# A change to a kernel

A Trainium2 kernel in Tile for eight cores. Each change is traced through the code before it is run; then its result is given, and at the end why.

## The inputs

From the reference program:

~~~python
D_MODEL = 1024
BATCH = 1
SEQ = 256
DEPTH = 2
GRID_W = 64
CTX_LEN = 256
EPS = 1e-6
GLA_HEADS = 4
GLA_DV = D_MODEL // 2 // GLA_HEADS
GLA_DK = GLA_DV // 2
GLA_RANK = 16
GLA_NORMALIZER = 16.0
GLA_CHUNK = 64
CONV_CH = D_MODEL // 2
CONV_WIDTH = 31
ATT_HEAD_DIM = 128
ATT_HEADS = D_MODEL // ATT_HEAD_DIM
ATT_KV_HEADS = max(1, ATT_HEADS // 4)
ATT_BLOCK = 128
ROPE_THETA = 10000.0
MOE_GROUPS = 4
MOE_EXPERTS_PER_GROUP = 4
MOE_EXPERTS = MOE_GROUPS * MOE_EXPERTS_PER_GROUP
MOE_TOP_K = 2
MOE_HIDDEN = D_MODEL // 2
N_EVEN = (DEPTH + 1) // 2
N_ODD = DEPTH // 2
EVEN_SPLITS = [GLA_HEADS * GLA_DK, GLA_HEADS * GLA_DK, GLA_HEADS * GLA_DV, GLA_HEADS * GLA_DV,
               GLA_RANK, GLA_RANK, CONV_CH, CONV_CH]
EVEN_IN = int(sum(EVEN_SPLITS))
EVEN_MIX = GLA_HEADS * GLA_DV + CONV_CH
ODD_IN = (ATT_HEADS + 2 * ATT_KV_HEADS) * ATT_HEAD_DIM
ODD_MIX = ATT_HEADS * ATT_HEAD_DIM
kernel_name = "hybrid_gla_conv_gqa_hmoe_dit"
~~~

The reference program's inputs, by name, type and shape, before any split over the cores:

~~~text
x: bfloat16 [1, 256, 1024]
c: bfloat16 [1, 1024]
ctx: bfloat16 [1, 256, 1024]
c_ctx: bfloat16 [1024]
ada_w: bfloat16 [2, 1024, 6144]
ada_b: bfloat16 [2, 6144]
even_w_in: bfloat16 [1, 1024, 2592]
even_dec_w_f: bfloat16 [1, 16, 256]
even_dec_b_f: bfloat16 [1, 256]
even_dec_w_b: bfloat16 [1, 16, 256]
even_dec_b_b: bfloat16 [1, 256]
even_gla_norm_g: bfloat16 [1, 128]
even_conv_w: bfloat16 [1, 31, 1, 512]
even_conv_b: bfloat16 [1, 512]
even_conv_norm_g: bfloat16 [1, 512]
even_conv_norm_b: bfloat16 [1, 512]
even_w_out: bfloat16 [1, 1024, 1024]
odd_w_in: bfloat16 [1, 1024, 1536]
odd_q_norm_g: bfloat16 [1, 128]
odd_k_norm_g: bfloat16 [1, 128]
odd_w_out: bfloat16 [1, 1024, 1024]
moe_w_group: bfloat16 [2, 1024, 4]
moe_b_group: bfloat16 [2, 4]
moe_w_router: bfloat16 [2, 1024, 4, 4]
moe_b_router: bfloat16 [2, 4, 4]
moe_w_gate: bfloat16 [2, 16, 1024, 512]
moe_w_up: bfloat16 [2, 16, 1024, 512]
moe_w_down: bfloat16 [2, 16, 512, 1024]
final_norm_g: bfloat16 [1024]
~~~

## The kernel

This version passes the check below. Parts that the changes do not touch are left out, as marked.

~~~python
from concourse import mybir
import concourse.bass as bass
import numpy as np
from contextlib import ExitStack
import ml_dtypes
G = [list(range(8))]
A = mybir.AluOpType
F = mybir.ActivationFunctionType
X = mybir.AxisListType.X
bf = mybir.dt.bfloat16
f32 = mybir.dt.float32
hf = mybir.dt.float16
ALL = ("core_a", "core_b", "hbm")
HD = ("core_a", "core_b")
EPS = 1e-6
def dump(nc, name, ap):
    pass
def input_shard_spec():
    return {
        "c": (None, ALL),
        "c_ctx": (ALL,),
        "ada_w": (None, ALL, None),
        "even_dec_w_f": (None, None, HD),
        "even_dec_b_f": (None, HD),
        "even_dec_w_b": (None, None, HD),
        "even_dec_b_b": (None, HD),
        "even_conv_w": (None, None, None, ALL),
        "even_conv_b": (None, ALL),
        "moe_w_gate": (None, ALL, None, None),
        "moe_w_up": (None, ALL, None, None),
        "moe_w_down": (None, ALL, None, None),
    }
def consts():
    i = np.arange(128)
    ident = np.eye(128)
    same = (i[:, None] // 64) == (i[None, :] // 64)
    mf = same & (i[:, None] <= i[None, :])
    mb = same & (i[:, None] >= i[None, :])
    bo = [3, 2, 1, 0, 7, 6, 5, 4]
    sel = np.zeros((128, 4, 2, 8))
    for t in range(4):
        for h in range(2):
            c = 2 * t + h
            sel[h * 64:(h + 1) * 64, t, 0, c] = 1
            sel[h * 64:(h + 1) * 64, t, 1, bo.index(c)] = 1
    ones = np.ones((128, 128))
    rk = 1.0 * (i[:, None] < i[None, :]) - 1000.0 * np.eye(128)
    b32 = (i[:, None] // 32) == (i[None, :] // 32)
    return np.concatenate([ident, mf, mb, ones, sel.reshape(128, 64), b32, rk], axis=1).astype(ml_dtypes.bfloat16)
def rope_table():
    t = np.arange(256)
    inv = 10000.0 ** (-np.arange(32) / 32.0)
    ang = np.concatenate([(t // 64)[:, None] * inv, (t % 64)[:, None] * inv], axis=1)
    cos2 = np.repeat(np.cos(ang), 2, axis=1)
    s = np.sin(ang)
    sin2 = np.stack([-s, s], axis=-1).reshape(256, 128)
    return np.concatenate([cos2, sin2], axis=1).astype(np.float32)
def kernel(tc, ins, outs):
    nc = tc.nc
    V, S, P, T = nc.vector, nc.scalar, nc.gpsimd, nc.tensor
# ... lines 61 to 63 left out
    with tc.sbuf_pool(name="sb", bufs=1) as sb, tc.psum_pool(name="ps", bufs=1) as psp, ExitStack() as stack:
        early = stack.enter_context(tc.sbuf_pool(name="early", bufs=1))
        cur = [early]
        def st(shape, dt=bf, name=None):
            return cur[0].tile(shape, dt, name=name)
        def pt_(shape, dt=bf, name=None):
            return sb.tile(shape, dt, name=name)
        def ps32(name="p"):
            return psp.tile([128, 512], f32, name=name, tag="bank", bufs=8)
        def psbf(name="pt", dt=bf):
            return psp.tile([128, 1024], dt, name=name, tag="bank", bufs=8)
        S.preload_act_table_set("natural_log_exp_and_others")
        cst = pt_([128, 832], name="cst")
        cdram = nc.inline_tensor(consts(), name="cst")
        c_sb = st([128, 2], name="c_sb")
        adaw = st([128, 6144], name="adaw")
        xin = st([128, 4, 1024], name="xin")
        nc.sync.dma_start(out=c_sb[:, 0:1], in_=ins["c_ctx"][:].rearrange("(p o) -> p o", o=1))
        nc.scalar.dma_start(out=c_sb[:, 1:2], in_=ins["c"][0].rearrange("(p o) -> p o", o=1))
        nc.sync.dma_start(out=adaw[:, 0:2048], in_=ins["ada_w"][0, :, 0:2048])
        nc.scalar.dma_start(out=xin[:, 0:2], in_=ins["ctx"][0].rearrange("(t p) d -> p t d", p=128))
        nc.sync.dma_start(out=xin[:, 2:4], in_=ins["x"][0].rearrange("(t p) d -> p t d", p=128))
        ident = cst[:, 0:128]
        mskf = cst[:, 128:256]
        mskb = cst[:, 256:384]
        ones = cst[:, 384:512]
        sel = cst[:, 512:576].rearrange("p (t d s) -> p t d s", t=4, d=2)
        b32 = cst[:, 576:704]
        rkm = cst[:, 704:832]
        win = ins["even_w_in"][0]
        wv = st([128, 8, 64], name="wv")
        wvz = st([128, 8, 192], hf, name="wvz")
        wz = st([128, 8, 32], name="wz")
        wq = st([128, 8, 128], name="wq")
        wk = st([128, 8, 128], name="wk")
        wrc = st([128, 8, 3, 64], name="wrc")
        def wsl(dst, start, n, eng):
            eng.dma_start(out=dst, in_=win[:, bass.ds(start, n)].rearrange("(k p) n -> p k n", p=128))
        nc.scalar.dma_start(out=cst[:], in_=cdram[:, :])
        vr = st([128, 128], name="vr")
        P.memset(vr[:], 0.0)
        nc.sync.dma_start(out=vr[0:96, :], in_=ins["ada_b"][:, :].flatten().rearrange("(r f) -> r f", f=128))
        wsl(wz[:], 1536, 32, nc.sync)
        dwb = st([32, 128], name="dwb")
        P.memset(dwb[:], 0.0)
        nc.scalar.dma_start(out=dwb[0:16, 0:64], in_=ins["even_dec_w_f"][0])
        nc.scalar.dma_start(out=dwb[16:32, 64:128], in_=ins["even_dec_w_b"][0])
        wsl(wv[:], 512 + 64 * pid, 64, nc.sync)
        wsl(wk[:, :, 0:64], 256 + 64 * hd, 64, nc.sync)
        wsl(wq[:, :, 0:64], 64 * hd, 64, nc.sync)
        decb = st([1, 128], name="decb")
        nc.scalar.dma_start(out=decb[:, 0:64], in_=ins["even_dec_b_f"][:, :])
        nc.scalar.dma_start(out=decb[:, 64:128], in_=ins["even_dec_b_b"][:, :])
        wsl(wrc[:, :, 1, :], 1568 + 64 * pid, 64, nc.sync)
        wsl(wrc[:, :, 2, :], 2080 + 64 * pid, 64, nc.sync)
        wsl(wrc[:, :, 0, :], 1024 + 64 * pid, 64, nc.sync)
        nc.sync.dma_start(out=vr[98:99, 0:64], in_=ins["even_conv_b"][:, :])
        nc.sync.dma_start(out=vr[98:99, 64:128], in_=ins["even_conv_b"][:, :])
        nc.sync.dma_start(out=vr[107:115, :], in_=ins["final_norm_g"][:].rearrange("(r f) -> r f", f=128))
        cw = st([31, 128], name="cw")
        nc.sync.dma_start(out=cw[:, 0:64], in_=ins["even_conv_w"][0, :, 0, :])
        nc.sync.dma_start(out=cw[:, 64:128], in_=ins["even_conv_w"][0, :, 0, :])
        bulk = []
        def big(o, i):
            d = nc.sync.dma_start(out=o, in_=i)
            if len(bulk) >= 2:
                tc.add_manual_dep(d.ins, bulk[-2].ins.name, mybir.DependencyInfo(mybir.DependencyClass.Sync, mybir.DependencyReason.DATA), reason="bulk loads")
            bulk.append(d)
        big(adaw[:, 2048:4096], ins["ada_w"][0, :, 2048:4096])
        big(adaw[:, 4096:6144], ins["ada_w"][0, :, 4096:6144])
        xo = st([64, 1024], name="xo")
        nc.sync.dma_start(out=xo[0:32, :], in_=ins["ctx"][0, bass.ds(pid * 32, 32), :])
        nc.sync.dma_start(out=xo[32:64, :], in_=ins["x"][0, bass.ds(pid * 32, 32), :])
        v4 = st([128, 3, 4], name="v4")
        nc.sync.dma_start(out=v4[:, 1, :], in_=ins["even_conv_norm_g"][0].rearrange("(q j) -> q j", j=4))
        nc.sync.dma_start(out=v4[:, 2, :], in_=ins["even_conv_norm_b"][0].rearrange("(q j) -> q j", j=4))
        for r in range(4):
            nc.sync.dma_start(out=v4[32 * r:32 * r + 32, 0, :], in_=ins["even_gla_norm_g"][0].rearrange("(q j) -> q j", j=4))
        wout = pt_([128, 2, 4, 1024], name="wout")
        for h in range(2):
            for j in range(2):
                big(wout[:, h, 2 * j:2 * j + 2], ins["even_w_out"][0].rearrange("(h q j) n -> q h j n", h=2, j=4)[:, h, 2 * j:2 * j + 2])
        rw = pt_([128, 2, 8, 20], name="rw")
        rb = pt_([1, 2, 20], name="rb")
        for l in range(2):
            nc.sync.dma_start(out=rw[:, l, :, 0:4], in_=ins["moe_w_group"][l].rearrange("(k p) n -> p k n", p=128))
# ... lines 150 to 152 left out
        def down_weights(l, wd):
            for h in range(2):
                for e in range(2):
                    big(wd[:, e, 2 * h:2 * h + 2], ins["moe_w_down"][l, e].rearrange("(k p) n -> p k n", p=128)[:, 2 * h:2 * h + 2])
        def moe_weights(l, mk):
            wg = mk([128, 2, 8, 512], name="wg%d" % l)
            wu = mk([128, 2, 8, 512], name="wu%d" % l)
            for e in range(2):
                for h in range(2):
                    ks = slice(4 * h, 4 * h + 4)
                    big(wg[:, e, ks], ins["moe_w_gate"][l, e].rearrange("(k p) n -> p k n", p=128)[:, ks])
                    big(wu[:, e, ks], ins["moe_w_up"][l, e].rearrange("(k p) n -> p k n", p=128)[:, ks])
            return wg, wu
        mw0 = moe_weights(0, pt_)
        wd = pt_([128, 2, 4, 1024], name="wd")
        down_weights(0, wd)
        owin = pt_([128, 8, 1536], name="owin")
        for k in range(0, 8, 2):
            big(owin[:, k:k + 2], ins["odd_w_in"][0].rearrange("(k p) n -> p k n", p=128)[:, k:k + 2])
        ropet = nc.inline_tensor(rope_table(), name="ropet")
        rope = pt_([128, 256], f32, name="rope")
        V.memset(rope[0:32, 0:128], 1.0)
        V.memset(rope[0:32, 128:256], 0.0)
        for j in range(1, 4):
            nc.sync.dma_start(out=rope[32 * j:32 * j + 32, :], in_=ropet[bass.ds(pid * 32, 32), :])
        gqk = pt_([128, 128], name="gqk")
        nc.sync.dma_start(out=gqk[0:64, :], in_=ins["odd_k_norm_g"][:, :].broadcast_to([64, 128]))
        nc.sync.dma_start(out=gqk[64:128, :], in_=ins["odd_q_norm_g"][:, :].broadcast_to([64, 128]))
        iot = pt_([128, 64], f32, name="iot")
        iotd = nc.inline_tensor(np.tile(np.arange(64, dtype=np.float32) - 1000.0, (128, 1)), name="iotd")
        nc.sync.dma_start(out=iot[:], in_=iotd[:, :])
        eps = pt_([128, 1], f32, name="eps")
        V.memset(eps[:], EPS)
        onef = pt_([1, 128], f32, name="onef")
        V.memset(onef[:], 1.0)
        identh = pt_([128, 128], hf, name="identh")
        V.tensor_copy(identh[:], ident)
        def act(o, i, f, **kw):
            return S.activation(o, i, f, **kw)
        def tt(o, a, b, op, eng=None):
            return (eng or V).tensor_tensor(o, a, b, op)
        def rstd_from(dst, src, scale):
            act(dst, src, F.Ln, scale=scale, bias=eps[0:dst.shape[0], :])
            act(dst, dst, F.Exp, scale=-0.5)
        def log_sigmoid(o, i, tmp):
            act(tmp, i, F.Abs)
            act(tmp, tmp, F.Exp, scale=-1.0)
            act(tmp, tmp, F.Ln, bias=1.0)
            V.scalar_tensor_tensor(o, i, 0.0, tmp, A.min, A.subtract)
        def sigmoid(o, i):
            log_sigmoid(o, i, o)
            act(o, o, F.Exp)
        def collective(dst, srcs, kind, pat, dsts=None, **kw):
            with tc.collective(replica_groups=G, shared_outs=[dst], sems=1) as cc:
                (r,) = cc.sems
                inc = 0
                for d, s_ in zip(dsts or [dst], srcs):
                    inc += cc.remote_dma_broadcast_einops(d, s_, remote_sem=r, **{kind: pat}, **kw)
                cc.wait_inc(r, inc, acquire=[dst])
        pv = psbf()
        T.transpose(pv[:, 0:128], vr[:], ident)
        vrT = pt_([128, 128], f32, name="vrT")
        V.tensor_copy(vrT[:], pv[:, 0:128])
        adab = vrT[:, 0:96].rearrange("p (l j) -> p l j", l=2)
        convb, fng = vrT[:, 98:99], vrT[:, 107:115]
        v4f = pt_([128, 3, 4], f32, name="v4f")
        V.tensor_copy(v4f[:], v4[:])
        glag, cng, cnb = v4f[:, 0, :], v4f[:, 1, :], v4f[:, 2, :]
        pv2 = psbf()
        T.transpose(pv2[:, 0:31], cw[:], ident[0:31, 0:31])
        cwT = st([128, 31], f32, name="cwT")
        V.tensor_copy(cwT[:], pv2[:, 0:31])
        diag = st([128, 31, 128], name="diag")
        th = st([128, 2], f32, name="th")
        act(th[:], c_sb[:], F.Exp, scale=-1.0)
        sc_ = st([128, 2], hf, name="silc")
        V.tensor_scalar(th[:], th[:], 1.0, None, A.add)
        V.reciprocal(th[:], th[:])
        tt(sc_[:], th[:], c_sb[:], A.mult)
        def mod_part(pieces, name):
            n = sum(b - a for _, a, b in pieces)
            pm = ps32()
            j = 0
            for l, a, b in pieces:
                for q in range(a, b):
                    T.matmul(pm[:, 2 * j:2 * j + 2], lhsT=adaw[:, 128 * q:128 * q + 128], rhs=sc_[:], start=True, stop=True)
                    j += 1
            ms = st([128, 2 * n], f32, name=name + "s")
            V.tensor_copy(ms[:], pm[:, 0:2 * n])
            mg = st([128, 8, 2 * n], f32, name=name + "g")
            collective(mg[:], [ms[:]], "repeat", "R p f -> S p R f")
            mr = pt_([128, n, 2], f32, name=name)
            V.tensor_reduce(mr[:].rearrange("p n c -> p (n c)"), mg[:].rearrange("p r f -> p f r"), X, A.add)
            j = 0
            for l, a, b in pieces:
                tt(mr[:, j:j + b - a, :], mr[:, j:j + b - a, :], adab[:, l, a:b].unsqueeze(2).broadcast_to([128, b - a, 2]), A.add)
                j += b - a
            return mr
        m0 = mod_part([(0, 0, 16)], "m0")
        V.tensor_scalar(m0[:, 8:16, :], m0[:, 8:16, :], 1.0, None, A.add)
        ss = st([128, 4], f32, name="ss")
        h0 = st([128, 8, 512], hf, name="h0")
        xn = xin[:].bitcast(hf)
        for t in (0, 2):
            act(h0[:, 0:2].rearrange("p a b -> p (a b)"), xin[:, t], F.Square, accum_out=ss[:, t:t + 1])
        for t in (1, 3):
            V.scalar_tensor_tensor(h0[:, 2:4].rearrange("p a b -> p (a b)"), xin[:, t], 1.0, xin[:, t], A.mult, A.mult, accum_out=ss[:, t:t + 1])
        rs = st([128, 4], f32, name="rs")
        rstd_from(rs[:], ss[:], 1.0 / 1024)
        for t in range(4):
            V.tensor_scalar(xn[:, t], xin[:, t], rs[:, t:t + 1], None, A.mult)
        for k in range(8):
            pt = psbf(dt=hf)
            for t in range(4):
                T.transpose(pt[:, 128 * t:128 * t + 128], xn[:, t, 128 * k:128 * k + 128], identh[:])
            act(h0[:, k, 0:256], pt[:, 0:256], F.Identity, scale=m0[:, 8 + k, 0:1], bias=m0[:, k, 0:1])
            V.tensor_scalar(h0[:, k, 256:512], pt[:, 256:512], m0[:, 8 + k, 1:2], m0[:, k, 1:2], A.mult, A.add)
        dump(nc, "h0", h0[:])
        xT = pt_([128, 8, 64], f32, name="xT")
        pt = psbf()
        for k in range(8):
            T.transpose(pt[:, 64 * k:64 * k + 64], xo[:, 128 * k:128 * k + 128], ident[0:64, 0:64])
        V.tensor_copy(xT[:].rearrange("p k t -> p (k t)"), pt[:, 0:512])
        pz = psbf()
        for k in range(8):
            T.transpose(pz[0:32, 128 * k:128 * k + 128], wz[:, k, :], ident)
        wzT = st([32, 8, 128], name="wzT")
        V.tensor_copy(wzT[:].rearrange("p k f -> p (k f)"), pz[0:32, :])
        for w2 in range(2):
            pw = ps32()
            for k in range(4):
                T.matmul(pw[:, 128 * k:128 * k + 128], lhsT=wzT[:, 4 * w2 + k, :], rhs=dwb[:], start=True, stop=True)
            V.tensor_copy(wvz[:, 4 * w2:4 * w2 + 4, 64:192], pw[:].rearrange("p (k f) -> p k f", k=4))
        P.tensor_copy(wvz[:, :, 0:64], wv[:])
        P.tensor_copy(wk[:, :, 64:128], wk[:, :, 0:64])
        P.tensor_copy(wq[:, :, 64:128], wq[:, :, 0:64])
        vt = st([128, 4, 64], hf, name="vt")
        zsb = st([128, 4, 128], f32, name="zsb")
        for j in range(2):
            pvz = ps32()
            for tt_ in range(2):
                t = 2 * j + tt_
                o = 192 * tt_
                for k in range(8):
                    T.matmul(pvz[:, o:o + 192], lhsT=h0[:, k, 128 * t:128 * t + 128], rhs=wvz[:, k, :], start=(k == 0), stop=False)
                T.matmul(pvz[:, o + 64:o + 192], lhsT=ones[0:1, :], rhs=decb[:], start=False, stop=True)
            pr = pvz[:, 0:384].rearrange("p (t f) -> p t f", t=2)
            V.tensor_copy(zsb[:, 2 * j:2 * j + 2, :], pr[:, :, 64:192])
            S.copy(vt[:, 2 * j:2 * j + 2, :], pr[:, :, 0:64])
        zf = zsb[:].rearrange("p t f -> p (t f)")
        az = st([128, 512], f32, name="az")
        la = st([128, 4, 128], hf, name="la")
        log_sigmoid(la[:].rearrange("p t f -> p (t f)"), zf, az[:])
        pA = ps32()
        for t in range(4):
            T.matmul(pA[0:64, 128 * t:128 * t + 128], lhsT=la[:, t, 0:64], rhs=mskf, start=True, stop=True)
            T.matmul(pA[64:128, 128 * t:128 * t + 128], lhsT=la[:, t, 64:128], rhs=mskb, start=True, stop=True)
        pL = ps32()
        for t in range(4):
# ... lines 312 to 315 left out
        eL = st([128, 8], f32, name="eL")
        act(Ep[:], pA[:], F.Exp, scale=1.0 / 16)
        act(En[:], pA[:], F.Exp, scale=-1.0 / 16)
        act(eL[:], pL[:, 0:8], F.Exp, scale=1.0 / 16)
        pk = ps32()
        for k in range(8):
            T.matmul(pk[:], lhsT=wk[:, k, :], rhs=h0[:, k, :], start=(k == 0), stop=(k == 7))
        pq = ps32()
        for k in range(8):
            T.matmul(pq[:], lhsT=wq[:, k, :], rhs=h0[:, k, :], start=(k == 0), stop=(k == 7))
        kt = st([128, 512], name="kt")
        qt = st([128, 512], name="qt")
        tt(kt[:], pk[:], En[:], A.mult)
        V.scalar_tensor_tensor(qt[:], pq[:], 0.125, Ep[:], A.mult, A.mult)
        for t in range(31):
            V.tensor_scalar(diag[:, t, :], ident, cwT[:, t:t + 1], None, A.mult)
        prj = []
        for w in range(3):
            pp = ps32()
            for k in range(8):
                T.matmul(pp[0:64, 0:256], lhsT=wrc[:, k, w, :], rhs=h0[:, k, 0:256], start=(k == 0), stop=(k == 7))
                T.matmul(pp[64:128, 0:256], lhsT=wrc[:, k, w, :], rhs=h0[:, k, 256:512], start=(k == 0), stop=(k == 7))
            prj.append(pp)
        pr_, pca, pcg = prj
# ... lines 340 to 350 left out
        for t in range(4):
            c = slice(128 * t, 128 * t + 128)
            T.matmul(patf[:, c], lhsT=kt[0:64, c], rhs=qt[0:64, c], start=True, stop=True)
            T.matmul(patb[:, c], lhsT=kt[64:128, c], rhs=qt[64:128, c], start=True, stop=True)
        atf = st([128, 4, 128], hf, name="atf")
        atb = st([128, 4, 128], hf, name="atb")
        P.memset(atf[:], 0.0)
        P.memset(atb[:], 0.0)
        imsk = st([128, 2, 128], mybir.dt.uint16, name="imsk")
        V.tensor_copy(imsk[:].rearrange("p a b -> p (a b)"), cst[:, 128:384])
        V.copy_predicated(atf[:], imsk[:, 0:1, :].broadcast_to([128, 4, 128]), patf[:].rearrange("p (t f) -> p t f", t=4))
        V.copy_predicated(atb[:], imsk[:, 1:2, :].broadcast_to([128, 4, 128]), patb[:].rearrange("p (t f) -> p t f", t=4))
        pkt = psbf()
        for t in range(4):
            T.transpose(pkt[:, 128 * t:128 * t + 128], kt[:, 128 * t:128 * t + 128], ident)
        ktt = st([128, 4, 128], name="ktt")
        V.tensor_copy(ktt[:].rearrange("p t f -> p (t f)"), pkt[:, 0:512])
        pU = [ps32(), ps32()]
        for t in range(4):
            for h in range(2):
                rr = slice(64 * h, 64 * h + 64)
                T.matmul(pU[h][:, 64 * t:64 * t + 64], lhsT=ktt[rr, t, :], rhs=vt[rr, t, :], start=True, stop=True)
        Us = st([128, 8, 64], f32, name="Us")
        for h in range(2):
# ... lines 375 to 377 left out
            for t in range(4):
                c = 2 * t + h
                s_ = 3 - c if c < 4 else 11 - c
                S.copy(Us[64:128, s_, :], pu[64:128, t, :])
        Ts = st([128, 8, 64], f32, name="Ts")
        Ss = st([128, 8, 64], hf, name="Ss")
# ... lines 384 to 392 left out
        for r in range(2):
            rr = slice(64 * r, 64 * r + 64)
            for i in range(2):
                t = 2 * r + i
                c = slice(128 * i, 128 * i + 128)
                T.matmul(po[rr, c], lhsT=vt[:, t, :], rhs=atf[:, t, :], start=True, stop=False)
                T.matmul(po[rr, c], lhsT=vt[:, t, :], rhs=atb[:, t, :], start=False, stop=False)
                for h in range(2):
                    ch = 2 * t + h
                    T.matmul(po[rr, 128 * i + 64 * h:128 * i + 64 * h + 64], lhsT=Ss[:, ch, :], rhs=qt[:, 64 * ch:64 * ch + 64],
                             start=False, stop=(h == 1))
        osb = st([128, 8, 32], hf, name="osb")
        V.tensor_copy(osb[:].rearrange("p s t -> p (s t)"), po[:, 0:256])
        dump(nc, "osb", osb[:])
        pc = ps32()
        for t in range(31):
            T.matmul(pc[:, 0:256], lhsT=diag[:, t, :], rhs=u[:, t:t + 256], start=(t == 0), stop=(t == 30))
        cv = st([128, 8, 32], hf, name="cv")
        act(cv[:].rearrange("p s t -> p (s t)"), pc[:, 0:256], F.Identity, bias=convb)
        dump(nc, "cv", cv[:])
        dump(nc, "rg", rg[:])
        def mod_mm(l, a, b, name):
            pm = ps32()
            for j, q in enumerate(range(a, b)):
                T.matmul(pm[:, 2 * j:2 * j + 2], lhsT=adaw[:, 128 * q:128 * q + 128], rhs=sc_[:], start=True, stop=True)
            ms = pt_([128, 2 * (b - a)], f32, name=name + "s")
            V.tensor_copy(ms[:], pm[:, 0:2 * (b - a)])
            return ms
        def mod_ag(ms, l, a, b, name, plus1):
            n = b - a
            mg = cur[0].tile([128, 8, 2 * n], f32, name=name + "g")
            collective(mg[:], [ms[:]], "repeat", "R p f -> S p R f")
            mr = pt_([128, n, 2], f32, name=name)
            V.tensor_reduce(mr[:].rearrange("p n c -> p (n c)"), mg[:].rearrange("p r f -> p f r"), X, A.add)
            tt(mr[:], mr[:], adab[:, l, a:b].unsqueeze(2).broadcast_to([128, n, 2]), A.add)
            for q in plus1:
                V.tensor_scalar(mr[:, 8 * q:8 * q + 8, :], mr[:, 8 * q:8 * q + 8, :], 1.0, None, A.add)
            return mr
        def to_owner(src, name):
            d = pt_([128, 4, 64], hf, name=name)
            collective(d[:], [src[0:64], src[64:128]], "rearrange", "R (p j) S f -> S (R p) j f",
                       dsts=[d[:, :, 0:32], d[:, :, 32:64]], sizes={"j": 4}, strict_dest=False)
            return d
# ... lines 436 to 445 left out
        def bc32(a):
            return a.unsqueeze(3).broadcast_to([128, a.shape[1], a.shape[2], 32])
        def v4d(a):
            return a.rearrange("p k (c t) -> p k c t", t=32)
# ... lines 450 to 510 left out
        def add_mod(xold, parts, g, sc, name):
# ... lines 512 to 515 left out
            for k0, k1, y in parts:
                ks = slice(k0, k1)
                tt(v4d(xn_[:, ks]), y.rearrange("p (k c t) -> p k c t", k=k1 - k0, t=32), bc32(g[:, ks]), A.mult)
                tt(xn_[:, ks], xn_[:, ks], xold[:, ks], A.add)
                act(sq[:, ks], xn_[:, ks], F.Square)
            for k0, k1, y in parts:
                ks = slice(k0, k1)
                if sc is not None:
                    tt(v4d(am[:, ks]), v4d(xn_[:, ks]), bc32(sc[:, ks]), A.mult)
                else:
                    tt(am[:, ks], xn_[:, ks], fng[:, ks].unsqueeze(2).broadcast_to([128, k1 - k0, n]), A.mult)
            pm = ps32()
            for k in range(8):
                T.matmul(pm[:, 0:n], lhsT=ones, rhs=sq[:, k, :], start=(k == 0), stop=(k == 7))
            r = pt_([128, n], f32, name=name + "r")
            rstd_from(r[:], pm[:, 0:n], 1.0 / 1024)
            return xn_, am, sq, r
        def modulated(am, r, sh, dt, name):
            n = am.shape[2]
            o = st([128, 8, n], dt, name=name)
            for q in range(2):
                ks = slice(4 * q, 4 * q + 4)
                tt(am[:, ks], am[:, ks], r[:].unsqueeze(1).broadcast_to([128, 4, n]), A.mult)
                if len(sh.shape) == 3 and sh.shape[2] == n:
                    tt(o[:, ks], am[:, ks], sh[:, ks], A.add)
                else:
                    tt(v4d(o[:, ks]), v4d(am[:, ks]), bc32(sh[:, ks]), A.add)
            return o
        def moe(am, sq, r, shr, mw, name, filler=None):
            shb, rwf, base = shr
            wg, wu = mw
            n = am.shape[2]
            J = n // 16
            sm = lambda shp, nm, dt=f32: st([n] + shp, dt, name=name + nm)
            pl = ps32()
            for k in range(8):
                T.matmul(pl[0:n, 32:33], lhsT=sq[:, k, :], rhs=ones[:, 0:1], start=(k == 0), stop=(k == 7))
            for k in range(8):
                T.matmul(pl[0:n, 0:20], lhsT=am[:, k, :], rhs=rwf[:, k, :], start=(k == 0), stop=(k == 7))
# ... lines 555 to 561 left out
            for q in range(2):
                ks = slice(4 * q, 4 * q + 4)
                tt(am2[:, ks], am[:, ks], r[:].unsqueeze(1).broadcast_to([128, 4, n]), A.mult)
                tt(hb[:, ks], am2[:, ks], shb[:, ks], A.add)
                pth = psbf()
                for k in range(4):
                    T.transpose(pth[0:n, 128 * k:128 * k + 128], hb[:, 4 * q + k, :], ident)
                (V.tensor_copy if q else S.copy)(hr[:, 512 * q:512 * q + 512], pth[0:n, 0:512])
            gm = sm([1], "gm")
            V.tensor_reduce(gm[:], lg[:, 0:4], X, A.max)
            ge, gs = sm([4], "ge"), sm([1], "gs")
            V.tensor_scalar(ge[:], lg[:, 0:4], gm[:], None, A.subtract)
            act(ge[:], ge[:], F.Exp, accum_out=gs[:])
            pen = sm([4], "pen")
            V.tensor_scalar(pen[:], lg[:, 0:4], gm[:], 1e30, A.is_lt, A.mult)
# ... lines 577 to 582 left out
            tt(d21[:], top[:, 1:2], top[:, 0:1], A.subtract)
            act(d21[:], d21[:], F.Exp)
            den, w12 = sm([1], "den"), sm([2], "w12")
            V.scalar_tensor_tensor(den[:], d21[:], 1.0, gs[:], A.add, A.mult)
# ... lines 587 to 594 left out
            with tc.collective(replica_groups=G, shared_outs=[hall[:], call[:]], sems=2) as cc:
                ra, rb_ = cc.sems
                i1 = cc.remote_dma_broadcast_einops(hall[:], hr[:], remote_sem=ra, repeat="R (j p) f -> S (R p) j f", sizes={"j": J}, strict_dest=False)
                i2 = cc.remote_dma_broadcast_einops(call[:], c2[:].rearrange("p (s e) -> p s e", s=8), remote_sem=rb_,
                                                    rearrange="R (j p) S e -> S (R p) j e", sizes={"j": J}, strict_dest=False)
                cc.wait_inc(ra, i1, acquire=[hall[:]])
                cc.wait_inc(rb_, i2, acquire=[call[:]])
            msk = st([128, J, 2], name=name + "mk")
            V.tensor_scalar(msk[:], call[:], 0.0, None, A.is_gt)
            wts = st([128, J, 2], hf, name=name + "wt")
            V.tensor_copy(wts[:], call[:])
            prk = ps32()
            T.matmul(prk[:, 0:2 * J], lhsT=rkm, rhs=msk[:].rearrange("p j e -> p (j e)"), start=True, stop=True)
            rk = st([128, J, 2], f32, name=name + "rk")
            V.tensor_copy(rk[:].rearrange("p j e -> p (j e)"), prk[:, 0:2 * J])
            pj = st([128, J, 2, 64], name=name + "pj")
            PS = [128, J, 2, 64]
            tt(pj[:], iot[:].unsqueeze(1).unsqueeze(1).broadcast_to(PS), rk[:].unsqueeze(3).broadcast_to(PS), A.is_equal)
            S.preload_act_table_set("silu_and_others")
            xg = st([128, 8, 2, J, 64], name=name + "xg")
            c = 0
            for j in range(J):
                for q in range(2):
                    pg = ps32()
                    for k in range(4):
                        T.matmul(pg[:, 128 * k:128 * k + 128], lhsT=hall[:, j, 512 * q + 128 * k:512 * q + 128 * k + 128], rhs=pj[:, j].rearrange("p e s -> p (e s)"), start=True, stop=True)
                    src = pg[:].rearrange("p (k e s) -> p k e s", k=4, e=2)
                    (V.tensor_copy if c % 2 else S.copy)(xg[:, 4 * q:4 * q + 4, :, j, :], src)
                    c += 1
            pw = ps32()
            for j in range(J):
                for e in range(2):
                    T.matmul(pw[64 * e:64 * e + 64, j:j + 1], lhsT=pj[:, j, e, :], rhs=wts[:, j, e:e + 1], start=True, stop=True)
            ws = st([128, J], f32, name=name + "ws")
            V.tensor_copy(ws[:], pw[:, 0:J])
            ppt = psbf()
            for j in range(J):
                T.transpose(ppt[:, 128 * j:128 * j + 128], pj[:, j].rearrange("p e s -> p (e s)"), ident)
            pjT = st([128, J, 128], name=name + "pT")
            V.tensor_copy(pjT[:].rearrange("p j t -> p (j t)"), ppt[:, 0:128 * J])
            NS = J * 64
            hT = st([128, 2, 4, NS], name=name + "hT")
            for e in range(2):
                for f in range(4):
                    pgu = ps32()
                    for w_, o in ((wg, 0), (wu, NS)):
                        for k in range(8):
                            T.matmul(pgu[:, o:o + NS], lhsT=w_[:, e, k, 128 * f:128 * f + 128], rhs=xg[:, k, e].rearrange("p j s -> p (j s)"), start=(k == 0), stop=(k == 7))
                    sg_ = cur[0].tile([128, NS], f32, name=name + "sg", tag="sg" + name, bufs=2)
                    act(sg_[:], pgu[:, 0:NS], F.Silu)
                    tt(hT[:, e, f, :], sg_[:], pgu[:, NS:2 * NS], A.mult)
            if filler is not None:
                filler()
            S.preload_act_table_set("natural_log_exp_and_others")
            ysl = st([128, J, 1024], name=name + "yl")
            ys = st([128, 8, 8, n], name=name + "ys")
            for j in range(J):
                for h in range(2):
                    py = ps32()
                    for f in range(4):
                        for e in range(2):
                            T.matmul(py[64 * e:64 * e + 64, :], lhsT=hT[:, e, f, 64 * j:64 * j + 64], rhs=wd[:, e, f, 512 * h:512 * h + 512], start=(f == 0), stop=(f == 3))
                    if h:
# ... lines 658 to 662 left out
            for j in range(J):
                for q in range(2):
                    pz = ps32()
                    for k in range(4):
                        T.matmul(pz[:, 128 * k:128 * k + 128], lhsT=ysl[:, j, 512 * q + 128 * k:512 * q + 128 * k + 128], rhs=pjT[:, j, :], start=True, stop=True)
                    src = pz[:].rearrange("p (k s t) -> p k s t", k=4, s=8)
                    if c % 2:
                        V.tensor_copy(ysv[:, 4 * q:4 * q + 4, :, j, :], src)
                    else:
                        S.copy(ysv[:, 4 * q:4 * q + 4, :, j, :], src)
                    c += 1
            yr = st([128, 8, 8, n], name=name + "yr")
            collective(yr[:], [ys[:]], "rearrange", "R p S k f -> S p R k f")
            parts = []
            for q in range(2):
                pys = ps32()
                for r_ in range(8):
                    T.matmul(pys[:, 0:4 * n], lhsT=ident, rhs=yr[:, r_, 4 * q:4 * q + 4].rearrange("p k f -> p (k f)"), start=(r_ == 0), stop=(r_ == 7))
                parts.append((4 * q, 4 * q + 4, pys[:, 0:4 * n]))
            return parts
        x1, am1, sq1, r1 = add_mod(xT[:], pouts, g1, sc2, "x1")
        dump(nc, "x1", x1[:])
        stack.close()
# ... lines 686 to 691 left out
        def scoped(nm, fn):
            with tc.sbuf_pool(name=nm, bufs=1, reuse_waits="tile") as p:
                cur[0] = p
                r = fn()
            cur[0] = late
            return r
        ml1 = []
        def mods1():
            ml1.append(mod_ag(msb, 1, 0, 48, "mb", (1, 4)))
        def moe0():
            parts = moe(am1, sq1, r1, sr0, mw0, "e", filler=mods1)
            mb = ml1[0]
            return add_mod(x1[:], parts, g2, mb[:, 8:16, :], "x2")
        x2, am2_, sq2, r2 = scoped("moe0", moe0)
        down_weights(1, wd)
# ... lines 707 to 711 left out
        def attention():
# ... lines 713 to 722 left out
            V.tensor_copy(qk[0:64, 0:2, :].rearrange("p h d -> p (h d)"), pkv[0:64, 0:256])
            S.copy(qk[64:128].rearrange("p h d -> p (h d)"), pq0[64:128, :])
            vsend = st([64, 256], hf, name="vsend")
            S.copy(vsend[:], pkv[0:64, 256:512])
            cg = st([128, 128], f32, name="cg")
            sg = st([128, 128], f32, name="sgn")
# ... lines 729 to 735 left out
            sqs = st([128, 4], f32, name="sqs")
            act(sq[:], qk[:], F.Square)
            V.tensor_reduce(sqs[:], sq[:], X, A.add)
            rstd_from(sqs[:], sqs[:], 1.0 / 128)
# ... lines 740 to 815 left out
~~~

## The check

Each version is built for the chip and then run in the instruction-level simulator with its race detector on. The run must end, and the outputs must be finite and agree with the reference within bounds. A version can fail by a data race, a semaphore race, a deadlock, NaN or inf, wrong values, a read of memory that it has not written, or a refusal by the build. The simulator fills memory that was never written with NaN and refuses most reads of bytes that still belong to an earlier tile. Tile gives a tile its slot at its first write; tiles of one tag take their slots in the order in which the code first writes them, while other ready work may be reordered; a deadlock over slots is found when the kernel is built.

## Change 1, to the kernel above

~~~diff
--- before.py
+++ after.py
@@ -72,17 +72,34 @@
             return psp.tile([128, 512], f32, name=name, tag="bank", bufs=8)
         def psbf(name="pt", dt=bf):
             return psp.tile([128, 1024], dt, name=name, tag="bank", bufs=8)
-        S.preload_act_table_set("natural_log_exp_and_others")
+        last = {"act": None, "table": None}
+        def after(inst, dep, kind=mybir.DependencyClass.NoSync):
+            tc.add_manual_dep(inst.ins, dep.ins.name, mybir.DependencyInfo(kind, mybir.DependencyReason.DATA), reason="order")
+        def table(name):
+            i = S.preload_act_table_set(name)
+            if last["act"] is not None:
+                after(i, last["act"])
+            last["table"] = i
+        def act(o, i, f, **kw):
+            r = S.activation(o, i, f, **kw)
+            if last["table"] is not None:
+                after(r, last["table"])
+            last["act"] = r
+            return r
+        table("natural_log_exp_and_others")
         cst = pt_([128, 832], name="cst")
         cdram = nc.inline_tensor(consts(), name="cst")
         c_sb = st([128, 2], name="c_sb")
         adaw = st([128, 6144], name="adaw")
         xin = st([128, 4, 1024], name="xin")
+        vr = st([96, 128], name="vr")
         nc.sync.dma_start(out=c_sb[:, 0:1], in_=ins["c_ctx"][:].rearrange("(p o) -> p o", o=1))
         nc.scalar.dma_start(out=c_sb[:, 1:2], in_=ins["c"][0].rearrange("(p o) -> p o", o=1))
-        nc.sync.dma_start(out=adaw[:, 0:2048], in_=ins["ada_w"][0, :, 0:2048])
-        nc.scalar.dma_start(out=xin[:, 0:2], in_=ins["ctx"][0].rearrange("(t p) d -> p t d", p=128))
+        nc.sync.dma_start(out=xin[:, 0:2], in_=ins["ctx"][0].rearrange("(t p) d -> p t d", p=128))
+        nc.scalar.dma_start(out=adaw[:, 0:2048], in_=ins["ada_w"][0, :, 0:2048])
+        nc.sync.dma_start(out=cst[:], in_=cdram[:, :])
         nc.sync.dma_start(out=xin[:, 2:4], in_=ins["x"][0].rearrange("(t p) d -> p t d", p=128))
+        nc.scalar.dma_start(out=vr[:, :], in_=ins["ada_b"][:, :].flatten().rearrange("(r f) -> r f", f=128))
         ident = cst[:, 0:128]
         mskf = cst[:, 128:256]
         mskb = cst[:, 256:384]
@@ -99,30 +116,24 @@
         wrc = st([128, 8, 3, 64], name="wrc")
         def wsl(dst, start, n, eng):
             eng.dma_start(out=dst, in_=win[:, bass.ds(start, n)].rearrange("(k p) n -> p k n", p=128))
-        nc.scalar.dma_start(out=cst[:], in_=cdram[:, :])
-        vr = st([128, 128], name="vr")
-        P.memset(vr[:], 0.0)
-        nc.sync.dma_start(out=vr[0:96, :], in_=ins["ada_b"][:, :].flatten().rearrange("(r f) -> r f", f=128))
         wsl(wz[:], 1536, 32, nc.sync)
         dwb = st([32, 128], name="dwb")
         P.memset(dwb[:], 0.0)
-        nc.scalar.dma_start(out=dwb[0:16, 0:64], in_=ins["even_dec_w_f"][0])
-        nc.scalar.dma_start(out=dwb[16:32, 64:128], in_=ins["even_dec_w_b"][0])
+        P.dma_start(out=dwb[0:16, 0:64], in_=ins["even_dec_w_f"][0])
+        P.dma_start(out=dwb[16:32, 64:128], in_=ins["even_dec_w_b"][0])
+        decb = st([1, 128], name="decb")
+        P.dma_start(out=decb[:, 0:64], in_=ins["even_dec_b_f"][:, :])
+        P.dma_start(out=decb[:, 64:128], in_=ins["even_dec_b_b"][:, :])
+        cw = st([33, 128], name="cw")
+        for h in range(2):
+            P.dma_start(out=cw[0:31, 64 * h:64 * h + 64], in_=ins["even_conv_w"][0, :, 0, :])
+            P.dma_start(out=cw[32:33, 64 * h:64 * h + 64], in_=ins["even_conv_b"][:, :])
         wsl(wv[:], 512 + 64 * pid, 64, nc.sync)
         wsl(wk[:, :, 0:64], 256 + 64 * hd, 64, nc.sync)
         wsl(wq[:, :, 0:64], 64 * hd, 64, nc.sync)
-        decb = st([1, 128], name="decb")
-        nc.scalar.dma_start(out=decb[:, 0:64], in_=ins["even_dec_b_f"][:, :])
-        nc.scalar.dma_start(out=decb[:, 64:128], in_=ins["even_dec_b_b"][:, :])
         wsl(wrc[:, :, 1, :], 1568 + 64 * pid, 64, nc.sync)
         wsl(wrc[:, :, 2, :], 2080 + 64 * pid, 64, nc.sync)
         wsl(wrc[:, :, 0, :], 1024 + 64 * pid, 64, nc.sync)
-        nc.sync.dma_start(out=vr[98:99, 0:64], in_=ins["even_conv_b"][:, :])
-        nc.sync.dma_start(out=vr[98:99, 64:128], in_=ins["even_conv_b"][:, :])
-        nc.sync.dma_start(out=vr[107:115, :], in_=ins["final_norm_g"][:].rearrange("(r f) -> r f", f=128))
-        cw = st([31, 128], name="cw")
-        nc.sync.dma_start(out=cw[:, 0:64], in_=ins["even_conv_w"][0, :, 0, :])
-        nc.sync.dma_start(out=cw[:, 64:128], in_=ins["even_conv_w"][0, :, 0, :])
         bulk = []
         def big(o, i):
             d = nc.sync.dma_start(out=o, in_=i)
@@ -131,6 +142,8 @@
             bulk.append(d)
         big(adaw[:, 2048:4096], ins["ada_w"][0, :, 2048:4096])
         big(adaw[:, 4096:6144], ins["ada_w"][0, :, 4096:6144])
+        fn8 = st([8, 128], name="fn8")
+        nc.sync.dma_start(out=fn8[:], in_=ins["final_norm_g"][:].rearrange("(r f) -> r f", f=128))
         xo = st([64, 1024], name="xo")
         nc.sync.dma_start(out=xo[0:32, :], in_=ins["ctx"][0, bass.ds(pid * 32, 32), :])
         nc.sync.dma_start(out=xo[32:64, :], in_=ins["x"][0, bass.ds(pid * 32, 32), :])
@@ -187,8 +200,6 @@
         V.memset(onef[:], 1.0)
         identh = pt_([128, 128], hf, name="identh")
         V.tensor_copy(identh[:], ident)
-        def act(o, i, f, **kw):
-            return S.activation(o, i, f, **kw)
         def tt(o, a, b, op, eng=None):
             return (eng or V).tensor_tensor(o, a, b, op)
         def rstd_from(dst, src, scale):
@@ -209,26 +220,18 @@
                 for d, s_ in zip(dsts or [dst], srcs):
                     inc += cc.remote_dma_broadcast_einops(d, s_, remote_sem=r, **{kind: pat}, **kw)
                 cc.wait_inc(r, inc, acquire=[dst])
-        pv = psbf()
-        T.transpose(pv[:, 0:128], vr[:], ident)
-        vrT = pt_([128, 128], f32, name="vrT")
-        V.tensor_copy(vrT[:], pv[:, 0:128])
-        adab = vrT[:, 0:96].rearrange("p (l j) -> p l j", l=2)
-        convb, fng = vrT[:, 98:99], vrT[:, 107:115]
-        v4f = pt_([128, 3, 4], f32, name="v4f")
-        V.tensor_copy(v4f[:], v4[:])
-        glag, cng, cnb = v4f[:, 0, :], v4f[:, 1, :], v4f[:, 2, :]
-        pv2 = psbf()
-        T.transpose(pv2[:, 0:31], cw[:], ident[0:31, 0:31])
-        cwT = st([128, 31], f32, name="cwT")
-        V.tensor_copy(cwT[:], pv2[:, 0:31])
-        diag = st([128, 31, 128], name="diag")
         th = st([128, 2], f32, name="th")
         act(th[:], c_sb[:], F.Exp, scale=-1.0)
         sc_ = st([128, 2], hf, name="silc")
         V.tensor_scalar(th[:], th[:], 1.0, None, A.add)
         V.reciprocal(th[:], th[:])
         tt(sc_[:], th[:], c_sb[:], A.mult)
+        vrT = pt_([128, 96], f32, name="vrT")
+        adab = vrT[:].rearrange("p (l j) -> p l j", l=2)
+        def adabias():
+            pv = psbf()
+            T.transpose(pv[:, 0:96], vr[:], ident[0:96, 0:96])
+            V.tensor_copy(vrT[:], pv[:, 0:96])
         def mod_part(pieces, name):
             n = sum(b - a for _, a, b in pieces)
             pm = ps32()
@@ -239,6 +242,7 @@
                     j += 1
             ms = st([128, 2 * n], f32, name=name + "s")
             V.tensor_copy(ms[:], pm[:, 0:2 * n])
+            adabias()
             mg = st([128, 8, 2 * n], f32, name=name + "g")
             collective(mg[:], [ms[:]], "repeat", "R p f -> S p R f")
             mr = pt_([128, n, 2], f32, name=name)
@@ -250,6 +254,19 @@
             return mr
         m0 = mod_part([(0, 0, 16)], "m0")
         V.tensor_scalar(m0[:, 8:16, :], m0[:, 8:16, :], 1.0, None, A.add)
+        pz = psbf()
+        for k in range(8):
+            T.transpose(pz[0:32, 128 * k:128 * k + 128], wz[:, k, :], ident)
+        wzT = st([32, 8, 128], name="wzT")
+        V.tensor_copy(wzT[:].rearrange("p k f -> p (k f)"), pz[0:32, :])
+        for w2 in range(2):
+            pw = ps32()
+            for k in range(4):
+                T.matmul(pw[:, 128 * k:128 * k + 128], lhsT=wzT[:, 4 * w2 + k, :], rhs=dwb[:], start=True, stop=True)
+            V.tensor_copy(wvz[:, 4 * w2:4 * w2 + 4, 64:192], pw[:].rearrange("p (k f) -> p k f", k=4))
+        P.tensor_copy(wvz[:, :, 0:64], wv[:])
+        P.tensor_copy(wk[:, :, 64:128], wk[:, :, 0:64])
+        P.tensor_copy(wq[:, :, 64:128], wq[:, :, 0:64])
         ss = st([128, 4], f32, name="ss")
         h0 = st([128, 8, 512], hf, name="h0")
         xn = xin[:].bitcast(hf)
@@ -268,37 +285,16 @@
             act(h0[:, k, 0:256], pt[:, 0:256], F.Identity, scale=m0[:, 8 + k, 0:1], bias=m0[:, k, 0:1])
             V.tensor_scalar(h0[:, k, 256:512], pt[:, 256:512], m0[:, 8 + k, 1:2], m0[:, k, 1:2], A.mult, A.add)
         dump(nc, "h0", h0[:])
-        xT = pt_([128, 8, 64], f32, name="xT")
-        pt = psbf()
-        for k in range(8):
-            T.transpose(pt[:, 64 * k:64 * k + 64], xo[:, 128 * k:128 * k + 128], ident[0:64, 0:64])
-        V.tensor_copy(xT[:].rearrange("p k t -> p (k t)"), pt[:, 0:512])
-        pz = psbf()
-        for k in range(8):
-            T.transpose(pz[0:32, 128 * k:128 * k + 128], wz[:, k, :], ident)
-        wzT = st([32, 8, 128], name="wzT")
-        V.tensor_copy(wzT[:].rearrange("p k f -> p (k f)"), pz[0:32, :])
-        for w2 in range(2):
-            pw = ps32()
-            for k in range(4):
-                T.matmul(pw[:, 128 * k:128 * k + 128], lhsT=wzT[:, 4 * w2 + k, :], rhs=dwb[:], start=True, stop=True)
-            V.tensor_copy(wvz[:, 4 * w2:4 * w2 + 4, 64:192], pw[:].rearrange("p (k f) -> p k f", k=4))
-        P.tensor_copy(wvz[:, :, 0:64], wv[:])
-        P.tensor_copy(wk[:, :, 64:128], wk[:, :, 0:64])
-        P.tensor_copy(wq[:, :, 64:128], wq[:, :, 0:64])
         vt = st([128, 4, 64], hf, name="vt")
         zsb = st([128, 4, 128], f32, name="zsb")
-        for j in range(2):
-            pvz = ps32()
-            for tt_ in range(2):
-                t = 2 * j + tt_
-                o = 192 * tt_
-                for k in range(8):
-                    T.matmul(pvz[:, o:o + 192], lhsT=h0[:, k, 128 * t:128 * t + 128], rhs=wvz[:, k, :], start=(k == 0), stop=False)
-                T.matmul(pvz[:, o + 64:o + 192], lhsT=ones[0:1, :], rhs=decb[:], start=False, stop=True)
-            pr = pvz[:, 0:384].rearrange("p (t f) -> p t f", t=2)
-            V.tensor_copy(zsb[:, 2 * j:2 * j + 2, :], pr[:, :, 64:192])
-            S.copy(vt[:, 2 * j:2 * j + 2, :], pr[:, :, 0:64])
+        pvz = [ps32() for _ in range(4)]
+        for k in range(8):
+            for t in range(4):
+                T.matmul(pvz[t][:, 0:192], lhsT=h0[:, k, 128 * t:128 * t + 128], rhs=wvz[:, k, :], start=(k == 0), stop=False)
+        for t in range(4):
+            T.matmul(pvz[t][:, 64:192], lhsT=ones[0:1, :], rhs=decb[:], start=False, stop=True)
+            V.tensor_copy(zsb[:, t, :], pvz[t][:, 64:192])
+            S.copy(vt[:, t, :], pvz[t][:, 0:64])
         zf = zsb[:].rearrange("p t f -> p (t f)")
         az = st([128, 512], f32, name="az")
         la = st([128, 4, 128], hf, name="la")
@@ -327,6 +323,25 @@
         qt = st([128, 512], name="qt")
         tt(kt[:], pk[:], En[:], A.mult)
         V.scalar_tensor_tensor(qt[:], pq[:], 0.125, Ep[:], A.mult, A.mult)
+        xT = pt_([128, 8, 64], f32, name="xT")
+        pt = psbf()
+        for k in range(8):
+            T.transpose(pt[:, 64 * k:64 * k + 64], xo[:, 128 * k:128 * k + 128], ident[0:64, 0:64])
+        V.tensor_copy(xT[:].rearrange("p k t -> p (k t)"), pt[:, 0:512])
+        v4f = pt_([128, 3, 4], f32, name="v4f")
+        V.tensor_copy(v4f[:], v4[:])
+        glag, cng, cnb = v4f[:, 0, :], v4f[:, 1, :], v4f[:, 2, :]
+        pv2 = psbf()
+        T.transpose(pv2[:, 0:31], cw[0:31, :], ident[0:31, 0:31])
+        T.transpose(pv2[:, 32:33], cw[32:33, :], ident[32:33, 32:33])
+        T.transpose(pv2[:, 64:72], fn8[:], ident[0:8, 0:8])
+        cwT = st([128, 31], f32, name="cwT")
+        V.tensor_copy(cwT[:], pv2[:, 0:31])
+        cbf = pt_([128, 9], f32, name="cbf")
+        V.tensor_copy(cbf[:, 0:1], pv2[:, 32:33])
+        V.tensor_copy(cbf[:, 1:9], pv2[:, 64:72])
+        convb, fng = cbf[:, 0:1], cbf[:, 1:9]
+        diag = st([128, 31, 128], name="diag")
         for t in range(31):
             V.tensor_scalar(diag[:, t, :], ident, cwT[:, t:t + 1], None, A.mult)
         prj = []
@@ -610,7 +625,7 @@
             pj = st([128, J, 2, 64], name=name + "pj")
             PS = [128, J, 2, 64]
             tt(pj[:], iot[:].unsqueeze(1).unsqueeze(1).broadcast_to(PS), rk[:].unsqueeze(3).broadcast_to(PS), A.is_equal)
-            S.preload_act_table_set("silu_and_others")
+            table("silu_and_others")
             xg = st([128, 8, 2, J, 64], name=name + "xg")
             c = 0
             for j in range(J):
@@ -645,7 +660,7 @@
                     tt(hT[:, e, f, :], sg_[:], pgu[:, NS:2 * NS], A.mult)
             if filler is not None:
                 filler()
-            S.preload_act_table_set("natural_log_exp_and_others")
+            table("natural_log_exp_and_others")
             ysl = st([128, J, 1024], name=name + "yl")
             ys = st([128, 8, 8, n], name=name + "ys")
             for j in range(J):
~~~

### Trace

1. The hunks in order.
 a. `last`, `after`, `table` and `act` are added at the top. They put NoSync edges between ACT table loads and activations.
 b. `vr` becomes [96,128]. The loads of `adaw`, `xin`, `cst` and `vr` are reordered over the sync and scalar queues.
 c. The `dwb`, `decb` and `cw` loads move to GpSimd. `cw` becomes [33,128], with the conv bias in row 32.
 d. `fn8` [8,128] takes `final_norm_g`.
 e. The old `act` and the old `pv`/`pv2` block go. `vrT` becomes [128,96], filled by `adabias()` inside `mod_part`.
 f. The `pz`/`wzT`/`wvz` block moves ahead of the `h0` work.
 g. `pvz` becomes four banks with a k-outer loop.
 h. `xT`, `v4f`, `pv2`, `cwT`, the new `cbf` and `diag` move after `qt`. `pv2` takes three transposes: columns 0:31, 32:33 and 64:72.
 i. Two `preload_act_table_set` calls in `moe` become `table`.

2. Table edges. Can they form a cycle? `table("silu_and_others")` depends on the latest earlier activation, and each `act` depends on the latest earlier table. Every edge runs from an earlier traced instruction to a later one on ACT, so program order satisfies them all. The first call finds `last["act"]` None and adds no edge. `S.copy` takes no edge and needs none for its data. No cycle arises.

3. `vr`. Is any byte read unwritten? The DMA fills rows 0:96 with the flattened `ada_b`: 2 × 6144 = 12288 = 96 × 128. The transpose reads `vr[:]` with `ident[0:96, 0:96]` and writes `pv[:, 0:96]`. `V.tensor_copy(vrT[:], pv[:, 0:96])` fills all 96 columns. Within `mod_part`, `adabias()` is traced before `tt(mr..., adab[...])`, so the read of `adab` finds its writer. Both `l=0` and `l=1` are covered. The 96 columns are an even count.

4. GpSimd loads. Source and destination types are those of the former HWDGE loads, which could not cast, so no cast arises on SWDGE. `dwb` is zeroed by `P.memset`, then rows 0:16 × 0:64 and 16:32 × 64:128 are loaded, so the K=32 matmul reads defined bytes. `decb` gets both halves. `cw` gets rows 0:31 and row 32, each in two 64-column halves. Row 31 stays unwritten, and the readers are only `cw[0:31, :]` and `cw[32:33, :]`, so no NaN enters.

5. The moved `wz` block. `wz`, `cst` and `dwb` are loaded above it. `pz` fills 8 × 128 columns of 32 partitions, a 2 KiB bank in bf16. `wvz` 64:192 comes from V and 0:64 from P, all before `pvz` uses it. Closed by `P.tensor_copy(wvz[:, :, 0:64], wv[:])`.

6. `pvz` with four banks. Could slots deadlock? First writes go in order: `pm`, `pv`, `pz`, two `pw`, eight `pt`, then `pvz[0..3]` at k=0. Eight slots exist, and each earlier tile has its reader traced before: each `pt` is evacuated by `act` and `V.tensor_scalar`, neither of which needs `pvz`. At k=0 four banks open; k=1 and k=7 add into them. Each bank has one group with `start=(k == 0)`, so no other start clears its bits. The bias matmul adds on 64:192 over set bits. V reads 64:192 and S reads 0:64 of one bank; Tile serializes two engines on the same bank. Shapes agree: `zsb[:, t, :]` has 128 columns, `vt[:, t, :]` 64.

7. Row groups in `pvz`. The k matmuls have K=128 and use all row groups; the bias has K=1 in row group 0. They share row group 0, so they are not disjoint row tiles. No conflict from this pair.

8. `pv2` values. The first transpose writes 31 bf16 columns; per the Trainium skill's PSUM page an odd count zeroes the following half-word, column 31. The second writes column 32 and zeroes 33; the third writes 64:72. The reads are 0:31, 32:33 and 64:72, so no padding is read. In program order the values would be correct.

9. `pv2` row tiles. Do the three writes come from one row tile? `T.transpose(pv2[:, 0:31], cw[0:31, :], ident[0:31, 0:31])` has operands on partitions 0..30, hence row group 0. `T.transpose(pv2[:, 32:33], cw[32:33, :], ident[32:33, 32:33])` has both operands at partition 32, hence the row tile at 32. `T.transpose(pv2[:, 64:72], fn8[:], ident[0:8, 0:8])` returns to row 0. All three write 128 partitions, that is, all four quadrants, of one bank, since `pv2` is a single `psbf()` tile.
 Is anything between them? They are adjacent in the PE code and all on TensorE, so Tile gives them queue order only, and queue order does not finish one row tile before another runs. The Trainium skill's PSUM page says different row tiles may not access one bank at the same time, that software must synchronize them, and that two such writes into one bank × quadrant raise the collision. The tensor engine page has row tiles of different row groups running concurrently, started about 4 ns apart. Disjoint columns do not help: the conflict goes by bank × quadrant.

10. Does printed code elsewhere keep row tiles apart? `patf` takes `kt[0:64, c]` and `patb` takes `kt[64:128, c]`, two tiles; `pU[h]` splits likewise by `rr`. `pv2` does not. The old `pv2` had only rows 0:31, and the conv bias came through the K=128 transpose of `vr`, so the conflict is new.

11. The rest of the moved block. `cbf[:, 0:1]` and `cbf[:, 1:9]` are filled before `convb` is used at `cv` and `fng` in `add_mod` (partly left out). `v4f`, `xT` and `diag` precede their printed readers. `xo` is still live in the early pool. Growth in SBUF is a few hundred bytes.

12. Weighing. The edges, new operands, first reads and slots close. One fault remains: adjacent transposes from row tiles 0 and 32 into `pv2`'s bank with no wait between them. It lies on every schedule that keeps them adjacent, and no printed line orders their completion. The forecast is a PSUM bank conflict between unordered TensorE writes, reported as a race. The remaining doubt is whether the check flags so short a pair.

Verdict before the run: it fails with a data race (chance of passing: 22 in 100).

### Result

The version failed with a data race.

~~~text
concourse.bass_interp.WorkerRaceCondition: Worker process crashed during simulation: 1 (exit code 1), 2 (exit code 1), 3 (exit code 1), 4 (exit code 1), 5 (exit code 1), 6 (exit code 1), 7 (exit code 1), 8 (exit code 1)
Worker 1 raised bass_rust.PsumBankConflict: PSUM bank conflict (core 0): PE WRITE(pt_461) and the earlier PE WRITE(pt_461) both use PSUM bank 5, partitions 0-31, and nothing orders them: the earlier instruction is PE instruction #284 and engine PE is only synchronized with PE instructions through #202. PSUM collision: two Tensor Engine matmuls from different row tiles (stationary operands at SBUF partitions 0 and 32, tiling mode 32x128) write the same PSUM bank quadrant (partitions 0-127 and 0-127) without ordering. The PE array runs different row tiles of one tiling mode concurrently; on trn2 [cut]
Prior Instruction I-462 :  PE Matmult out=[dt.bfloat16@pt_461_set:[[1024, 128], [1, 31]]] in=[dt.bfloat16@cst_111_set:[[832, 31], [1, 31]], dt.bfloat16@cw_137_set:[[128, 31], [1, 128]]] start_tensor_calc=True stop_tensor_calc=True is_transpose=True tile_size=(32, 128) tile_position=(0, 0) ldweights=False  layer=timed_kernel
Current Instruction I-463 :  PE Matmult out=[dt.bfloat16@pt_461_set+32:[[1024, 128], [1, 1]]] in=[dt.bfloat16@cst_111_set+26656:[[832, 1], [1, 1]], dt.bfloat16@cw_137_set+4096:[[128, 1], [1, 128]]] start_tensor_calc=True stop_tensor_calc=True is_transpose=True tile_size=(32, 128) tile_position=(32, 0) ldweights=False  layer=timed_kernel
Prior Instruction Traceback:
File "kernel.py", line 335, in kernel
T.transpose(pv2[:, 0:31], cw[0:31, :], ident[0:31, 0:31])
Current Instruction Traceback:
File "kernel.py", line 336
~~~

## Trying a fix

Step 9 found it: I-462 and I-463 are its transposes of `cw[0:31, :]` and `cw[32:33, :]`, row tiles 0 and 32, both writing `pt_461` in bank 5. PE was synchronized only through #202, short of #284. The row-32 output needs its own PSUM tile.

~~~diff
--- before.py
+++ after.py
@@ -334,10 +334,11 @@
         pv2 = psbf()
         T.transpose(pv2[:, 0:31], cw[0:31, :], ident[0:31, 0:31])
-        T.transpose(pv2[:, 32:33], cw[32:33, :], ident[32:33, 32:33])
+        pv3 = psbf()
+        T.transpose(pv3[:, 0:1], cw[32:33, :], ident[32:33, 32:33])
         T.transpose(pv2[:, 64:72], fn8[:], ident[0:8, 0:8])
         cwT = st([128, 31], f32, name="cwT")
         V.tensor_copy(cwT[:], pv2[:, 0:31])
         cbf = pt_([128, 9], f32, name="cbf")
-        V.tensor_copy(cbf[:, 0:1], pv2[:, 32:33])
+        V.tensor_copy(cbf[:, 0:1], pv3[:, 0:1])
         V.tensor_copy(cbf[:, 1:9], pv2[:, 64:72])
         convb, fng = cbf[:, 0:1], cbf[:, 1:9]
~~~

Live PSUM tiles never share a bank, so row tile 32 now writes `pv3` alone, while the transposes of `cw[0:31, :]` and `fn8` both use row tile 0 in `pv2`. The patch takes one more of the eight rotating banks; its only reader follows directly and needs no later tile, so a slot deadlock is unlikely. The one-column output is zero-padded into column 1, which is never read. A fault in code after the stopping point may still show. Chance of passing: 86 in 100.

The patched version passed the check.

The run confirms that `pv3` takes row tile 32 out of the bank of `pv2`; the patched version was not run on a chip. This cures the fault: the two writes may still overlap, but in different banks, and the patch states no order between them. The price is one more turn of the eight PSUM slots. The moved loads and the conv bias in row 32 of `cw` stay. The printed code shows no other place to mend.

## Why change 1 failed

The deciding rule stands in the PSUM page of the Trainium skill: different row tiles may not access one PSUM bank at the same time, and software must order them. Before the change the conv bias came through the K=128 transpose of `vr`, so `pv2` had one writer. A chip would be exposed too: the page records error 1004 or silently wrong sums for such writes. This pair was not run there.

The trace in hindsight. The forecast was right, and step 9 decided it. The order of first writes in step 6, recounted in the changed code, is as it says, and its slot argument holds: the check passed with one PSUM tile more.

The result settles step 12's doubt whether the check flags so short a pair: it does. The third transpose, back at row 0, is not named by the message; the patched version keeps it in `pv2`, beside the first one and in the same row tile.

To carry over. When a change adds a transpose or matmul whose operands start at another 32-partition row group, check whether a neighbouring TensorE write from a different row tile targets the same PSUM bank and quadrant with no wait between; disjoint columns do not help.
